# A change to a kernel

A Trainium2 kernel in raw Bass. Each change is traced through the code before it is run; then its result is given, and at the end why.

## The inputs

From the reference program:

~~~python
D_MODEL = 1024
BATCH = 1
SEQ = 512
DEPTH = 2
GRID_W = 64
CTX_LEN = 256
MIX_WIDTH = D_MODEL
NA_HEADS = 6
NA_HEAD_DIM = 64
NA_WIDTH = NA_HEADS * NA_HEAD_DIM
NA_WIN_H = 8
NA_WIN_W = 16
NA_QBLOCK = 16
NA_STRIP = NA_QBLOCK + NA_WIN_W
DIFF_HEADS = 4
DIFF_QK_DIM = 48
DIFF_V_DIM = 2 * DIFF_QK_DIM
DIFF_WIDTH = DIFF_HEADS * DIFF_V_DIM
DIFF_QBLOCK = 128
ROPE_BASE = 10000.0
CONV_WIDTH = MIX_WIDTH - NA_WIDTH - DIFF_WIDTH
CONV_TAPS = 31
COL_SPLITS = (NA_WIDTH, NA_WIDTH, DIFF_WIDTH, DIFF_WIDTH,
              NA_WIDTH, NA_WIDTH, DIFF_WIDTH, DIFF_WIDTH,
              CONV_WIDTH, CONV_WIDTH, CONV_WIDTH)
IN_COLS = 4 * NA_WIDTH + 4 * DIFF_WIDTH + 3 * CONV_WIDTH
EPS = 1e-6
NEG_INF = -1e30
CHUNK = 64
NORM_EPS = 1e-6
FFN_HALF = 0.5
D_FF = 2816
A_HEAD_DIM = 64
A_WIDTH = D_MODEL // 2
A_HEADS = A_WIDTH // A_HEAD_DIM
W_LORA = 64
A_LORA = 64
G_LORA = 128
GN_EPS = 64e-5
A_PROJ = 3 * A_WIDTH + W_LORA + A_LORA + G_LORA
B_WIDTH = D_MODEL // 2
B_BLOCKS = 8
def setup_inputs(seed=0):
    out = dict(first_inputs(seed))
    for name, value in second_inputs(seed + 1).items():
        if name != "x":
            out[name + "_2"] = value
    return out
def setup_inputs(seed=0):
    import zlib
    import numpy as np
    out = dict(_drawn_inputs(seed))
    spreads = {}
    factors = {'na_rpb': 8.0,
     'diff_lq1': 3.847,
     'diff_lk1': 3.18,
     'conv_b': 3.907,
     'conv_ln_b': 6.978,
     'l0_k_k_2': 34.151,
     'l0_k_a_2': 4.872,
     'l0_lnx_b_2': 5.23,
     'l0_gate_a_b_2': 8.0,
     'l0_gate_x_b_2': 8.0,
     'l0_ffn2_post_g_2': 3.397,
     'l1_ffn1_post_g_2': 3.596,
     'l1_ffn2_pre_g_2': 3.256,
     'l1_ffn2_post_g_2': 4.622,
     'l1_mix_post_g_2': 3.031}
    for name, (base, spread) in spreads.items():
        noise = np.random.default_rng([zlib.crc32(name.encode()), seed]).standard_normal(out[name].shape)
        drawn = base * np.exp(spread * noise) if base else spread * noise
        out[name] = __import__('jax').numpy.asarray(drawn.astype(out[name].dtype))
    for name, factor in factors.items():
        out[name] = (out[name] * factor).astype(out[name].dtype)
    return out
~~~

## The kernel

This version passes the check below. Parts that the changes do not touch are left out, as marked.

~~~python
import itertools
import math
from contextlib import ExitStack
import numpy as np
import concourse.bass as bass
from concourse import mybir
P = 128
D = 1024
DT = D // P
T = 512
TC = 256
TA = T + TC
# ... lines 13 to 17 left out
DF_HEADS, DF_QK = 4, 48
DF_V = 2 * DF_QK
# ... lines 20 to 29 left out
HD = 64
CH = 128
NCH = T // CH
# ... lines 33 to 55 left out
    at, out = 0, {}
# ... lines 57 to 111 left out
    def sig(self, name, *event, by=1):
        if name not in self.sems:
            self.sems[name] = self.new("s_" + name)
        self.count[name] = self.count.get(name, 0) + by
        self.latest = (self.sems[name], self.count[name])
        if event:
            self.value[event] = self.latest
        return self.sems[name], by
    def also(self, *event):
        self.value[event] = self.latest
    def at(self, *event):
        return self.value[event] if self.final else (None, 0)
    def last(self):
        return self.latest
# ... lines 126 to 128 left out
    def wait_ge(self, sem, value):
        if self.final and self.reached.get(id(sem), 0) < value:
            self.reached[id(sem)] = value
            self.e.wait_ge(sem, value)
class Mute:
    def then_inc(self, sem, by):
        return self
# ... lines 136 to 140 left out
def build(nc, ins, out_dram):
# ... lines 142 to 144 left out
    X_AXIS = mybir.AxisListType.X
    ADD, SUB, MUL, MAX = ALU.add, ALU.subtract, ALU.mult, ALU.max
    ctx = ExitStack()
    with ctx:
# ... lines 149 to 151 left out
        sig, also, at, last = counts.sig, counts.also, counts.at, counts.last
# ... lines 153 to 164 left out
        psum = ctx.enter_context(nc.psum_tensor("banks", [P, 4096], f32))
        banks = [psum[:, 512 * i:512 * i + 512] for i in range(8)]
# ... lines 167 to 239 left out
        def round_weights(q, e, n, more=None):
            while q.w <= ahead(n, more):
                m = q.w
                q.w += 1
                if order[m][2]:
                    k = split_no[m]
                    slot, before = slots[k]
# ... lines 247 to 265 left out
        def mm(e, out, lhsT, rhs, first, stop):
            return e.matmul(out, lhsT, rhs, start=first, stop=stop, skip_group_check=True)
# ... lines 268 to 277 left out
        class Squares:
# ... lines 279 to 286 left out
            def square(self, q, e, s, j, src):
                w = src.shape[-1]
                c0 = self.spans[s][1][0]
                if self.on_pe:
# ... lines 291 to 293 left out
                    e.activation(self.slot_at(i)[:, 0:w], src, ACT.Square).then_inc(
                        *sig("square", *self.tag, "square", s, j))
                    return
                if j == 0:
                    e.activation(self.acc[:, c0:c0 + w], src, ACT.Square).then_inc(*sig("square", *self.tag, "square", s, j))
# ... lines 299 to 305 left out
                e.activation(self.slot_at(i)[:, 0:w], src, ACT.Square).then_inc(*sig("square", *self.tag, "square", s, j))
# ... lines 307 to 333 left out
            def root(self, q, e, s):
# ... lines 335 to 337 left out
                e.activation(rs, banks[self.bank0 + s][:, 0:c1 - c0], ACT.Ln, scale=1.0 / D, bias=eps).then_inc(
                    *sig("log_square", *self.tag, "log", s))
                q.wait_ge(*last())
                e.activation(rs, rs, ACT.Exp, scale=-0.5).then_inc(*sig("rstd", *self.tag, "rstd", s))
        class Norm:
# ... lines 343 to 362 left out
            def act(self, q, e):
                for s in range(len(spans(self.total))):
                    for i, j, c0, c1 in self.each(s):
                        q.wait_ge(*at(self.tag, "full", i))
                        e.activation(h_hi[:, j, c0:c1], self.full[i % 3][:, 0:c1 - c0], ACT.Identity,
                                     bias=self.shift(j, s)).then_inc(*sig("h_hi", self.tag, "hi", i))
# ... lines 369 to 407 left out
        class Unscaled:
# ... lines 409 to 413 left out
            def act(self, q, e, j):
                q.wait_ge(*at(*self.x_event(0, j)))
                e.activation(g_hi[:, j, :], X(j, 0), ACT.Identity, scale=self.gain(j)).then_inc(
# ... lines 417 to 565 left out
        class ToTokens:
# ... lines 567 to 597 left out
            def act(self, q, e, by_columns=None):
                for i, (m, s, c0, c1, u, bank) in enumerate(self.groups):
# ... lines 600 to 606 left out
                    e.activation(out, bank, ACT.Copy).then_inc(*sig("evicted_act", "evicted", u))
# ... lines 608 to 706 left out
        class Split:
            def __init__(self, tag, tiles):
                self.tag, self.tiles = tag, tiles
            def hi(self, q, e, i):
                hi, lo, src = self.tiles[i]
                e.activation(hi, src, ACT.Copy).then_inc(*sig("z_hi", self.tag, "z hi", i))
# ... lines 713 to 728 left out
        class Ffn:
# ... lines 730 to 760 left out
            def act(self, q, e):
                for half, (project, out) in enumerate(self.halves):
                    for m, s, c0, c1, u, bank in project.each():
                        round_weights(q, e, project.pieces[m])
                        if m % 2:
# ... lines 766 to 772 left out
                            e.activation(self.a_hi[:, j, :], a, ACT.Copy).then_inc(*sig("a_hi", self.tag, "a hi", half, j))
# ... lines 774 to 813 left out
        class Modulation:
# ... lines 815 to 820 left out
            def begin_act(self, q, e):
# ... lines 822 to 826 left out
                for l in range(DEPTH):
                    e.activation(lam_cols[l][:, 0:2], banks[7][:, 2 * l:2 * l + 2], ACT.Exp).then_inc(
                        *sig("mod_exp", "lambda exp", l))
            def begin_pe(self, q, e, norm):
                q.wait_ge(*at("products"))
                mm(e, banks[7][:, 0:4], ones[0:DF_QK, :], self.prod[0:DF_QK], True, True).then_inc(
# ... lines 833 to 850 left out
            def begin_dve(self, q, e):
                e.memset(self.cond, 0.0).then_inc(*sig("mod_step", "cond zero"))
                for l in range(DEPTH):
                    e.tensor_tensor(self.prod[0:DF_QK, 2 * l:2 * l + 2], col(f"lq{l}", 0, 2, DF_QK),
                                    col(f"lk{l}", 0, 2, DF_QK), MUL).then_inc(*sig("mod_step", "products"))
# ... lines 856 to 887 left out
            def round_pe(self, q, e, i):
# ... lines 889 to 891 left out
                for k in (2 * turn, 2 * turn + 1):
                    q.wait_ge(*at("raw", piece_no["w_mod", 8 * n + k]))
# ... lines 894 to 924 left out
        class NaStage:
            KEYS = (0, GRID_W, 3 * GRID_W, 4 * GRID_W)
            TILES = ((0, 1), (4, 5), (5, 6), (2, 3))
            def __init__(self, l, total, place, mix, norm, mod):
                self.l, self.total, self.mix, self.tag, self.mod = l, total, mix, f"na{l}", mod
                self.norm = norm
                self.kT, self.qT, self.v = place.take(3, TA), place.take(3, TA), place.take(9, NA_W)
                self.s = [place.take(2, T) for _ in range(3)]
                self.pt = [place.take(2, T) for _ in range(2)]
                side = mix[:, 3:9, :].rearrange("p a b -> p (a b)")
                self.bias = [side[:, i * 1536:(i + 1) * 1536].rearrange("p (i b n) -> p i b n", i=2, b=3)
# ... lines 936 to 938 left out
                self.k_of = Project(names(0), P, norm, TA)
                self.v_of = ByColumns(Project(names(1), P, norm, TA), self.v, [self.s[n][:, 0, :] for n in range(2)])
                self.g_of = Project(names(5), P, norm, total)
                self.q_of = Project(names(4), P, norm, total)
                self.steps = [(p, b) for p in range(3) for b in range(5 if total == TA else 4)]
# ... lines 944 to 948 left out
            def st(self, k):
                return stat[:, 16 * (k % 4):16 * (k % 4) + 16]
# ... lines 951 to 972 left out
            def scores_pe(self, q, e, k):
# ... lines 974 to 976 left out
                for part in range(2):
                    for i in range(2):
                        h = slice(64 * i, 64 * i + 64)
                        if b < 4:
                            keys = (T, TA) if part else (self.KEYS[b], self.KEYS[b] + 256)
                            queries = slice(b * P, (b + 1) * P)
                        else:
                            keys, queries = (T, TA), slice(T + part * P, T + (part + 1) * P)
                        t = mm(e, self.bank(k, i)[:, 256 * part:256 * part + 256], self.qT[h, p, queries],
                               self.kT[h, p, keys[0]:keys[1]], True, True)
                t.then_inc(*sig("na_scores", self.tag, "s", k))
            def turn_pe(self, q, e, k):
                p, b = self.steps[k]
                q.wait_ge(*at(self.tag, "diag", k))
                for i in range(2):
                    if k:
                        q.wait_ge(*at(self.tag, "copied", k - 1, i))
# ... lines 994 to 997 left out
            def values_pe(self, q, e, k):
                p, b = self.steps[k]
                q.wait_ge(*at(self.tag, "copied", k, 0))
                q.wait_ge(*at(self.tag, "copied", k, 1))
# ... lines 1002 to 1006 left out
                for j, n in enumerate(tiles):
                    for i in range(2):
                        c = b * P if b < 4 else j // 2 * P
                        t = mm(e, banks[6][64 * i:64 * i + 64, c:c + P], self.v[:, n, (2 * p + i) * 64:(2 * p + i + 1) * 64],
                               self.pt[k % 2][:, i, j * P:(j + 1) * P], j == 0 or (b == 4 and j == 2),
                               j == 3 or (b == 4 and j == 1))
                t.then_inc(*sig("na_values", self.tag, "o", k))
            def act(self, q, e):
                for m, s, c0, c1, u, bank in self.k_of.each():
# ... lines 1016 to 1018 left out
                    e.activation(out if s else self.by_columns(out), bank if s else self.by_rows(bank), ACT.Copy).then_inc(
                        *sig("evicted_act", "evicted", u))
                self.v_of.act(q, e, by_columns=self)
                for m, s, c0, c1, u, bank in self.g_of.each():
                    round_weights(q, e, self.g_of.pieces[m])
                    q.wait_ge(*at("projected", u))
                    e.activation(self.mix[:, m, c0:c1], bank, ACT.Silu).then_inc(*sig("evicted_act", "evicted", u))
# ... lines 1026 to 1032 left out
            def copy(self, q, e, k, i):
# ... lines 1034 to 1036 left out
                out = self.pt[k % 2][:, i, :]
                if i == 0:
                    e.activation(out, banks[4], ACT.Copy).then_inc(*sig("na_copied_act", self.tag, "copied", k, 0))
                else:
                    e.tensor_copy(out, banks[5]).then_inc(*sig("na_copied_dve", self.tag, "copied", k, 1))
            def exp_act(self, q, e, k):
                p, b = self.steps[k]
                st = self.st(k)
                for i in range(2):
# ... lines 1046 to 1049 left out
                    for u in range(2):
# ... lines 1051 to 1053 left out
                        e.activation(s[:, c], src[:, c], ACT.Exp, bias=st[:, n:n + 1],
                                     accum_out=st[:, 8 + 2 * i + u:9 + 2 * i + u]).then_inc(
# ... lines 1056 to 1074 left out
            def max_dve(self, q, e, k):
                p, b = self.steps[k]
                st = self.st(k)
                q.wait_ge(*at(self.tag, "s", k))
                if b == 0:
                    q.wait_ge(*at(self.tag, "bias", p))
                for i in range(2):
                    bank = self.bank(k, i)
                    if b < 4:
                        if k >= 3:
                            q.wait_ge(*at(self.tag, "turned", k - 3, i))
                        e.tensor_tensor_reduce(self.s[k % 3][:, i, 0:256], bank[:, 0:256],
                                               self.bias[p % 2][:, i, (0, 1, 1, 2)[b], :], 1.0, NEG, ADD, MAX,
                                               st[:, 2 * i:2 * i + 1]).then_inc(*sig("softmax"))
                        e.reduce_max(st[:, 2 * i + 1:2 * i + 2], bank[:, 256:512], X_AXIS).then_inc(*sig("softmax"))
                        q.wait_ge(*last())
                        e.tensor_scalar(st[:, 4 + 2 * i:5 + 2 * i], st[:, 2 * i:2 * i + 1], st[:, 2 * i + 1:2 * i + 2], -1.0,
                                        MAX, MUL).then_inc(*sig("softmax", self.tag, "max", k, i))
                    else:
                        e.reduce_max(st[:, 2 * i:2 * i + 2], bank.rearrange("p (u n) -> p u n", u=2), X_AXIS).then_inc(
                            *sig("softmax"))
                        q.wait_ge(*last())
                        e.tensor_scalar(st[:, 4 + 2 * i:6 + 2 * i], st[:, 2 * i:2 * i + 2], -1.0, None, MUL).then_inc(
                            *sig("softmax", self.tag, "max", k, i))
            def sums_dve(self, q, e, k):
                p, b = self.steps[k]
                st = self.st(k)
                q.wait_ge(*at(self.tag, "exp", k, 0))
                q.wait_ge(*at(self.tag, "exp", k, 1))
                if b < 4:
                    both = st[:, 8:12].rearrange("p (i u) -> p i u", i=2)
                    e.tensor_tensor(st[:, 0:2], both[:, :, 0], both[:, :, 1], ADD).then_inc(*sig("softmax"))
                    q.wait_ge(*last())
                    e.reciprocal(st[:, 12:14], st[:, 0:2]).then_inc(*sig("softmax"))
                else:
                    e.reciprocal(st[:, 12:16], st[:, 8:12]).then_inc(*sig("softmax"))
# ... lines 1111 to 1113 left out
                for n in range(2 if b < 4 else 4):
                    at4 = 2 * n if b < 4 else n
                    e.tensor_scalar(self.diag[k % 2][:, at4, :], ident, st[:, 12 + n:13 + n], None, MUL).then_inc(
                        *sig("softmax", self.tag, "diag", k))
            def out_dve(self, q, e, k):
# ... lines 1119 to 1125 left out
                else:
                    m = self.mix[:, p, T:TA]
                    e.tensor_tensor(m, banks[6][:, 0:TC], m, MUL).then_inc(*sig("na_out", self.tag, "out", k))
            def fetch_bias(self, q, e, p):
                if p == 2:
                    q.wait_ge(*at(self.tag, "max", self.steps.index((0, 3)), 1))
                e.dma_start(self.bias[p % 2].rearrange("p i b n -> p (i b n)"), ins[f"rpb{self.l}"][p]).then_inc(
                    *sig(f"rpb{p % 2}", self.tag, "bias", p, by=16))
            def pool(self, q, e):
                for p in range(2):
                    q.wait_ge(*at(self.norm.tag, "lo", (len(spans(TA))) * DT - 1))
# ... lines 1137 to 1141 left out
        class LateStage:
            def __init__(self, l, total, place, mix, norm, mod):
                self.l, self.total, self.mix, self.tag, self.mod = l, total, mix, f"late{l}", mod
                self.kd, self.qd = place.take(4, TA), place.take(4, TA)
# ... lines 1146 to 1149 left out
                self.raw = [place.take(T) for _ in range(2)]
# ... lines 1151 to 1155 left out
                self.k_of = Project(names(2), P, norm, TA)
                self.v_of = ToTokens(Project(names(3), P, norm, TA), self.v, self.raw)
                self.q_of = Project(names(6), P, norm, total)
                self.g_of = Project(names(7), DF_V, norm, total)
                place = Area(h_at)
                self.p1, self.p2 = [place.take(TA) for _ in range(2)], [place.take(TA) for _ in range(2)]
                self.pt = [place.take(TA) for _ in range(2)]
                self.o_sb, self.o_sq = [place.take(DF_V) for _ in range(2)], place.take(DF_V)
# ... lines 1164 to 1166 left out
                two = total == TA
                self.taps_at = (10, 6, 4, 2, 4) if two else (10, 6, 4, 4, 2)
                self.ln_at = {"mean": 1, "square": (1, 3), "sum": (2, 4), "root": (2, 4), "silu": 6} if two else {
                    "mean": 0, "square": (0,), "sum": (1,), "root": (1,), "silu": 2}
# ... lines 1171 to 1176 left out
            def conv_act(self, q, e):
                k = 0
                for project, m, piece, s, c0, c1, u, bank in self.conv_parts():
                    round_weights(q, e, project.pieces[piece])
                    if 2 <= m < 4:
# ... lines 1182 to 1184 left out
                        e.activation(self.raw[k % 2][:, 0:c1 - c0], bank, ACT.Sigmoid).then_inc(
                            *sig("evicted_act", "evicted", u))
                        k += 1
                    if m >= 4:
                        q.wait_ge(*at("projected", u))
                        e.activation(self.mix[:, 3 + m, c0:c1], bank, ACT.Silu).then_inc(
                            *sig("evicted_act", "evicted", u))
            def conv_dve(self, q, e):
# ... lines 1193 to 1195 left out
                for project, m, piece, s, c0, c1, u, bank in self.conv_parts():
# ... lines 1197 to 1201 left out
                    elif m < 4:
                        uu = self.u[:, m - 2, a:a + n]
                        q.wait_ge(*at("evicted", u))
                        e.tensor_tensor(uu, uu, self.raw[k % 2][:, 0:n], MUL).then_inc(
# ... lines 1206 to 1214 left out
            def rot_pe(self, q, e, project, name, i, m, s):
# ... lines 1216 to 1220 left out
                mm(e, banks[6], C("rot"), self.raw[i % 2], True, True).then_inc(
                    *sig("rotated", self.tag, name, "rot", i))
            def rope_pe(self, q, e, project, name):
# ... lines 1224 to 1226 left out
                    i = groups.index((m, s))
                    for r in todo:
                        if i and r[1:] == groups[i - 1]:
                            self.rot_pe(q, e, project, name, *r)
                project.pe(q, e, behind)
                for r in todo:
                    if r[1:] == groups[-1]:
# ... lines 1234 to 1239 stand in the diff
                    for t in self.v_of.all_turns()[-2:]:
                        q.wait_ge(*at("turned", t))
                for m, s, c0, c1, u, bank in project.each():
# ... lines 1243 to 1255 stand in the diff
                    if i >= 2:
                        q.wait_ge(*at(self.tag, name, "rope", i - 2))
                    elif name == "q":
                        q.wait_ge(*at(self.tag, "k", "rope", 3))
                    e.tensor_tensor(self.tmp[i % 2], banks[6], C("sin"), MUL).then_inc(
                        *sig("rope_sin", self.tag, name, "sin", i))
                    beside(i)
            def rope_pool(self, q, e, project, name, dst):
                for n in project.pieces:
                    rest_of_weights(q, e, n)
                    for i, m, s in self.rotated(project):
                        if project.pieces[m] != n:
                            continue
                        d = dst[:, m, 0:T]
                        q.wait_ge(*at("evicted", project.group(m, s)))
                        e.tensor_tensor(d, self.raw[i % 2], C("cos"), MUL).then_inc(
# ... lines 1272 to 1276 left out
            def keys(self, k):
                return TC if self.steps[k][1] >= 4 else TA
            def scores(self, k):
                return psum[:, 1536 * (k % 2):1536 * (k % 2) + 1536].rearrange("p (w n) -> p w n", w=2)
            def st(self, k):
                return stat[:, 16 * (k % 4):16 * (k % 4) + 16]
            def pe(self, q, e, drain):
# ... lines 1284 to 1298 left out
                for s, *_ in self.ln_parts():
                    q.wait_ge(*at(self.tag, "ln root", s))
# ... lines 1301 to 1320 left out
            def scores_pe(self, q, e, k):
                h_, i = self.steps[k]
                c = slice(i * P, (i + 1) * P)
                s = self.scores(k)
                if k >= 2:
                    q.wait_ge(*at(self.tag, "exp", k - 2, 1))
                local = self.keys(k) == TA
                for parts in zip((512, 0, 256), (256, 512, 0)) if local else ((0, 0),):
                    for w, a in enumerate(parts):
                        if w and local and a == 0:
                            q.wait_ge(*at(self.tag, "s shared", k))
                        r, keys = slice(64 * w, 64 * w + 64), a - 256 if a else T
                        t = mm(e, s[:, w, a:a + 256], self.qd[r, h_, c], self.kd[r, h_, keys:keys + 256], True, True)
# ... lines 1334 to 1336 left out
            def turn_pe(self, q, e, k):
                p = self.p1[k % 2]
                q.wait_ge(*at(self.tag, "p", k))
                if k >= 2:
                    q.wait_ge(*at(self.tag, "fin", k - 2))
                if k:
                    q.wait_ge(*at(self.tag, "copied", k - 1, 0))
                for j in range(2):
# ... lines 1345 to 1352 stand in the diff
            def values_pe(self, q, e, k):
                h_, i = self.steps[k]
# ... lines 1355 to 1366 stand in the diff
                    q.wait_ge(*at(self.tag, "copied", k + 1, 0))
                if k:
                    q.wait_ge(*at(self.tag, "fin", k - 1))
                turned(e, banks[7][0:DF_V, 0:P], self.o_sb[k % 2]).then_inc(*sig("diff_back", self.tag, "back", k))
            def act(self, q, e, out_piece, drain):
                self.conv_act(q, e)
                self.rope_act(q, e, self.k_of, "k", self.kd)
# ... lines 1374 to 1378 left out
                for g, (m, s, c0, c1, u, bank) in enumerate(self.g_of.each()):
                    round_weights(q, e, self.g_of.pieces[m])
                    q.wait_ge(*at("projected", u))
                    e.activation(self.mix[0:96, 3 + m, c0:c1], bank, ACT.Silu).then_inc(
                        *sig("evicted_act", "evicted", u))
# ... lines 1384 to 1386 left out
                for k in range(self.n + 3):
                    if k >= 3:
                        self.root_act(q, e, k - 3)
                    if 2 <= k < self.n + 2:
                        self.copy_act(q, e, k - 2)
                    if k < self.n:
                        self.exp_act(q, e, k)
# ... lines 1394 to 1401 stand in the diff
                e.activation(st[:, 11:12], st[:, 10:11], ACT.Exp, scale=-0.5).then_inc(
                    *sig("diff_root", self.tag, "o root", k))
            def copy_act(self, q, e, k):
                if k >= 2:
                    q.wait_ge(*at(self.tag, "values", k - 2))
                q.wait_ge(*at(self.tag, "turned", k, 0))
                e.activation(self.pt[k % 2][:, 0:TC], banks[7][:, 0:TC], ACT.Copy).then_inc(
                    *sig("diff_copied", self.tag, "copied", k, 0))
                if self.keys(k) == TA:
                    q.wait_ge(*at(self.tag, "turned", k, 1))
                    e.activation(self.pt[k % 2][:, TC:TA], banks[6], ACT.Copy).then_inc(
                        *sig("diff_copied", self.tag, "copied", k, 1))
            def exp_act(self, q, e, k):
                st, n = self.st(k), self.keys(k)
                q.wait_ge(*at(self.tag, "max", k))
# ... lines 1417 to 1424 stand in the diff
                    for m in range(2):
                        yy, uu = self.y[:, m, 0:self.n_y], self.u[:, m, k:k + self.n_y]
                        w = col(f"conv_w{self.l}", m * TAPS + k)
                        if k == 0:
                            e.tensor_scalar(yy, uu, w, col(f"conv_b{self.l}", m), MUL, ADD).then_inc(
                                *sig("taps", self.tag, "tap", m, 0))
                        else:
# ... lines 1432 to 1434 left out
            def dve(self, q, e, drain):
# ... lines 1436 to 1443 left out
                self.rope_dve(q, e, self.k_of, "k", some(self.taps_at[2]))
                self.v_of.dve(q, e, some(self.taps_at[3]))
                self.mod_dve(q, e, 2)
                self.rope_dve(q, e, self.q_of, "q", some(self.taps_at[4]))
                for _ in taps:
                    pass
                self.ln_dve(q, e)
# ... lines 1451 to 1458 stand in the diff
                        self.max_dve(q, e, k)
                    if 1 <= k <= self.n:
                        self.combine_dve(q, e, k - 1)
# ... lines 1462 to 1477 stand in the diff
                q.wait_ge(*at(self.tag, "back", k))
                e.scalar_tensor_tensor(m, banks[7][0:DF_V, 0:P], lam_cols[self.l][0:DF_V, 0:1], m, MUL, MUL).then_inc(
                    *sig("diff_fin", self.tag, "fin", k))
# ... lines 1481 to 1489 stand in the diff
                p1, p2 = self.p1[k % 2][:, 0:n], self.p2[k % 2][:, 0:n]
                q.wait_ge(*at(self.tag, "exp", k, 1))
                e.reciprocal(st[:, 6:8], st[:, 4:6]).then_inc(*sig("softmax"))
                q.wait_ge(*last())
                e.scalar_tensor_tensor(st[:, 8:9], st[:, 4:5], lam_cols[self.l][:, 3:4], st[:, 7:8], MUL, MUL).then_inc(
                    *sig("softmax"))
                q.wait_ge(*last())
                e.scalar_tensor_tensor(p1, p2, st[:, 8:9], p1, MUL, ADD).then_inc(*sig("softmax", self.tag, "p", k))
# ... lines 1498 to 1509 left out
            def ln_squares(self, s, w):
                return [self.ln_sq[m][:, 0:w] if s == 0 else self.ln_sq[1][:, m * TC:m * TC + w] for m in range(2)]
# ... lines 1512 to 1529 left out
            def ln_act(self, q, e, g):
                eps = const[:, CONSTS["eps"][0]:CONSTS["eps"][0] + 1]
                for s, c0, c1, w, a in self.ln_parts():
                    if g == self.ln_at["root"][s]:
# ... lines 1534 to 1537 left out
                        e.activation(rs, banks[4 + s][:, 0:w], ACT.Ln, scale=1.0 / CONV_W, bias=eps).then_inc(
                            *sig("ln_act"))
                        q.wait_ge(*last())
                        e.activation(rs, rs, ACT.Exp, scale=-0.5).then_inc(*sig("ln_act", self.tag, "ln root", s))
                    if g == self.ln_at["square"][s]:
                        for m in range(2):
# ... lines 1544 to 1546 left out
                            e.activation(self.ln_squares(s, w)[m], self.y[:, m, a:a + w], ACT.Square).then_inc(
# ... lines 1548 to 1550 left out
            def ln_silu(self, q, e):
                for s, c0, c1, w, a in self.ln_parts():
                    for m in range(2):
                        yy = self.y[:, m, a:a + w]
                        q.wait_ge(*at(self.tag, "ln scaled", s, m))
                        e.activation(yy, yy, ACT.Silu, bias=col(f"ln_b{self.l}", m)).then_inc(
                            *sig("ln_act", self.tag, "ln silu", s, m))
            def ln_dve(self, q, e):
# ... lines 1559 to 1564 left out
                for s, c0, c1, w, a in self.ln_parts():
                    q.wait_ge(*at(self.tag, "ln root", s))
# ... lines 1567 to 1578 left out
        class FirstLayer:
            LAST, EARLY = 6, (0, 1, 2, 3, 4, 5, 7, 8)
            def __init__(self, l, total, x_event, mod):
                self.l, self.total, self.mod, self.tag = l, total, mod, f"layer{l}"
                base = Area(mod_end)
                mix = base.take(9, TA)
                self.norm = Norm(self.tag, TA, lambda j, s: gs[l][:, j, s:s + 1], lambda j, s: mods[l][:, j, s:s + 1],
                                 x_event, Area(mod_end + 4 * 3 * TA), on_pe=l > 0)
# ... lines 1587 to 1618 left out
            def begin_dve(self, q, e):
                self.mod.begin_dve(q, e)
                q.wait_ge(*at("scale", 0))
# ... lines 1622 to 1677 left out
        class EvenMixer:
# ... lines 1679 to 1681 left out
            def __init__(self, x_event):
# ... lines 1683 to 1717 left out
                self.root = self.side[0]
# ... lines 1719 to 1785 left out
            def bank_free(self, q, *key):
# ... lines 1787 to 1793 left out
                keys, i = list(of), of[key] - n
                if i >= 0:
                    q.wait_ge(*at(self.tag, "left", *keys[i]))
# ... lines 1797 to 1922 left out
            def keys_pe(self, q, e, c):
                q.wait_ge(*at(self.tag, "k decayed", 3))
                for i in range(3):
                    src, dst = self.tok(i, c)
# ... lines 1927 to 2083 left out
            def early_act(self, q, e, i):
                if i == 7:
                    q.wait_ge(*at(self.tag, "shifted in", 0))
                    e.activation(self.lo_t[0:64], self.pa[0:64, 12, 1:T + 1], ACT.Tanh).then_inc(*sig("rwkv_step"))
                    e.activation(self.lo_t[64:128], self.pa[64:128, 12, 1:T + 1], ACT.Copy).then_inc(
# ... lines 2089 to 2092 left out
                if i in (9, 10):
                    for p in (0, 1) if i == 9 else (2, 3):
                        q.wait_ge(*at(self.tag, "made", "w", p))
                        e.activation(self.wt[:, p, :, 1:CH + 1], self.by_chunk(self.bank("w", p)), ACT.Sigmoid,
                                     bias=col("w0", p)).then_inc(*sig("rwkv_left_act", self.tag, "left", "w", p))
                        q.wait_ge(*at(self.tag, "made", "a", p))
                        e.activation(self.at_[:, p, :], self.bank("a", p), ACT.Sigmoid, bias=col("a0", p)).then_inc(
                            *sig("rwkv_left_act", self.tag, "left", "a", p))
                    for p in (0, 1) if i == 9 else (2, 3):
                        q.wait_ge(*at(self.tag, "kk raw", p))
                        e.activation(self.side[p], self.kk[:, p, :], ACT.Square).then_inc(
                            *sig("rwkv_step", self.tag, "kk square", p))
                if i == 12:
                    q.wait_ge(*at(self.tag, "made", "kk"))
                    e.activation(self.root, self.bank("kk"), ACT.Sqrt).then_inc(
                        *sig("rwkv_left_act", self.tag, "left", "kk"))
            RATE = math.exp(-0.5)
            def decay_act(self, q, e, p):
# ... lines 2111 to 2114 left out
                e.activation(self.tot[:, p, 0:NCH], self.wt[:, p, :, CH // 2], ACT.Exp, scale=-self.RATE).then_inc(
                    *sig("rwkv_step"))
                for c in range(NCH):
                    e.activation(dec[:, c, :], self.wt[:, p, c, :], ACT.Exp, scale=-self.RATE,
                                 bias=self.tot[:, p, 2 * NCH + c:2 * NCH + c + 1]).then_inc(
                        *sig("rwkv_step", self.tag, "decay", p))
            def inverse_act(self, q, e, p):
# ... lines 2122 to 2125 left out
                for c in range(NCH):
                    e.activation(inv[:, c, :], self.wt[:, p, c, 1:CH + 1], ACT.Exp, scale=self.RATE,
                                 bias=self.tot[:, p, 3 * NCH + c:3 * NCH + c + 1]).then_inc(
                        *sig("rwkv_step", self.tag, "inverse", p))
                q.wait_ge(*at(self.tag, "decay", p))
                e.activation(self.tot[:, p, NCH:2 * NCH], dec[:, :, CH], ACT.Copy).then_inc(
                    *sig("rwkv_step", self.tag, "whole", p))
            def softplus_act(self, q, e):
# ... lines 2134 to 2137 left out
                e.activation(c8[:, 0:4], c8[:, 0:4], ACT.Exp, scale=-1.0).then_inc(*sig("rwkv_step"))
                q.wait_ge(*last())
                e.activation(c8[:, 0:4], c8[:, 0:4], ACT.Ln, bias=ones[:, 0:1]).then_inc(
                    *sig("rwkv_step", self.tag, "softplus"))
            def tokens_act(self, q, e, c):
                for i in range(3):
                    src, dst = self.tok(i, c)
                    q.wait_ge(*at(self.tag, "made", "tok", c, i))
                    e.activation(dst, self.bank("tok", c, i), ACT.Copy).then_inc(
                        *sig("rwkv_left_act", self.tag, "left", "tok", c, i))
            def chunk_act(self, q, e, c, beside):
                for n_l in range(1, 7):
                    for g in range(2):
                        q.wait_ge(*at(self.tag, "made", "t1", c, n_l, g))
                        e.activation(self.t1_m[:, 4 * g:4 * g + 4, :],
                                     self.bank("t1", c, n_l, g).rearrange("p (n b) -> p n b", n=4), ACT.Copy).then_inc(
# ... lines 2154 to 2160 left out
                for odd in range(2):
                    q.wait_ge(*at(self.tag, "made", "rhs", c, odd))
                    e.activation(self.rhs[:, 256 * odd:256 * odd + 256], self.bank("rhs", c, odd)[:, 0:256],
                                 ACT.Copy).then_inc(*sig("rwkv_left_act", self.tag, "left", "rhs", c, odd))
                next(beside, None)
                q.wait_ge(*at(self.tag, "made", "sa", c))
                e.activation(self.sa, self.bank("sa", c), ACT.Copy).then_inc(
                    *sig("rwkv_left_act", self.tag, "left", "sa", c))
                q.wait_ge(*at(self.tag, "made", "y", c))
                e.activation(self.pa[:, 8:12, 1 + c * CH:1 + (c + 1) * CH],
                             self.bank("y", c).rearrange("p (a b) -> p a b", a=4), ACT.Copy).then_inc(
                    *sig("rwkv_left_act", self.tag, "left", "y", c))
            def square_act(self, q, e, c):
                q.wait_ge(*at(self.tag, "left", "mean", c))
                e.activation(self.in_pairs(self.rhs), self.y_of(c), ACT.Square).then_inc(
                    *sig("rwkv_step", self.tag, "y square", c))
            def root_act(self, q, e, c):
# ... lines 2178 to 2180 left out
                e.activation(self.sa, self.bank("var", c), ACT.Ln, scale=1.0 / HD, bias=gn_eps).then_inc(
                    *sig("rwkv_left_act", self.tag, "left", "var", c))
                q.wait_ge(*last())
                e.activation(self.sa, self.sa, ACT.Exp, scale=-0.5).then_inc(*sig("rwkv_step", self.tag, "y rstd", c))
            def rglru_act(self, q, e):
                tm = self.pa[:, 13, 1:T + 1]
                for p in range(4):
# ... lines 2188 to 2193 left out
                    for g, bias, out in ((0, "ga_b", self.a_t), (1, "gx_b", self.u_t)):
# ... lines 2195 to 2197 left out
                        e.activation(out, banks[6 + g], ACT.Sigmoid, bias=col(bias, p)).then_inc(
# ... lines 2199 to 2201 left out
                    e.activation(tm, self.a_t, ACT.Tanh, scale=-1.0).then_inc(*sig("rglru_act", self.tag, "tanh a", p))
                    q.wait_ge(*last())
                    e.activation(self.a_t, self.a_t, ACT.Exp).then_inc(*sig("rglru_act", self.tag, "exp a", p))
# ... lines 2205 to 2211 left out
                    e.activation(tm, gb, ACT.Square).then_inc(*sig("rglru_act", self.tag, "gb square", p))
# ... lines 2213 to 2215 left out
                    e.activation(tm, tm, ACT.Tanh, scale=math.sqrt(2.0 / math.pi)).then_inc(
# ... lines 2217 to 2272 left out
            def early_dve(self, q, e, i):
# ... lines 2274 to 2290 left out
                if i == 12:
                    q.wait_ge(*at(self.tag, "left", "kk"))
                    e.tensor_scalar(self.root, self.root, 1e-12, None, MAX).then_inc(*sig("rwkv_dve"))
                    q.wait_ge(*last())
                    e.reciprocal(self.root, self.root).then_inc(*sig("rwkv_dve", self.tag, "kk rstd"))
# ... lines 2296 to 2543 left out
        class StickBreaking:
# ... lines 2545 to 2612 left out
            def scores_pe(self, q, e, h, j):
                b0, tile, part = 64 * (h % 2), h // 2, self.PLACE[j][0]
                before = h - (3 if part == 1 else 2)
# ... lines 2616 to 2682 left out
            def dve(self, q, e):
                self.norm.scaled(q)
                for m, s, c0, c1, u, bank in self.qk_of.each():
                    x, scale = self.qk[:, m, :], HD ** -0.5 if m < 8 else 1.0
# ... lines 2687 to 2741 left out
            def before(self, e, v):
# ... lines 2743 to 2854 left out
        at, n = CONSTS[name]
# ... lines 2856 to 2894 left out
        at = np.clip(q - WIN_W // 2, 0, GRID_W - WIN_W)
# ... lines 2896 to 2901 left out
    I = {k: np.asarray(v) for k, v in inp.items()}
# ... lines 2903 to 2907 left out
        at, n = COLUMNS[name]
# ... lines 2909 to 2924 left out
        for g, at in IN_PIECE.items():
# ... lines 2926 to 2978 left out
    at = 0
# ... lines 2980 to 2996 left out
~~~

## The check

Each version is built for the chip and then run in the instruction-level simulator with its race detector on. The run must end, and the outputs must be finite and agree with the reference within bounds. A version can fail by a data race, a semaphore race, a deadlock, NaN or inf, wrong values, a read of memory that it has not written, or a refusal by the build. The simulator fills memory that was never written with NaN and refuses most reads of bytes that still belong to an earlier tile.

## Change 1, to the kernel above

~~~diff
--- before.py
+++ after.py
@@ -1234,6 +1234,7 @@
                         self.rot_pe(q, e, project, name, *r)
             def rope_act(self, q, e, project, name, dst):
                 which = {(m, s): i for i, m, s in self.rotated(project)}
+                scale = DF_QK ** -0.5 if name == "q" else 1.0
                 if name == "k":
                     q.wait_ge(*at(self.tag, "glu", 2 * len(spans(self.total)) - 1))
                 else:
@@ -1243,13 +1244,15 @@
                     round_weights(q, e, project.pieces[m])
                     q.wait_ge(*at("projected", u))
                     if c0 >= T:
-                        e.activation(dst[:, m, c0:c1], bank, ACT.Copy).then_inc(*sig("evicted_act", "evicted", u))
+                        e.activation(dst[:, m, c0:c1], bank, ACT.Copy, scale=scale).then_inc(
+                            *sig("evicted_act", "evicted", u))
                     else:
                         i = which[m, s]
                         if i >= 2:
                             q.wait_ge(*at(self.tag, name, "rot", i - 2))
                             q.wait_ge(*at(self.tag, name, "cos", i - 2))
-                        e.activation(self.raw[i % 2], bank, ACT.Copy).then_inc(*sig("evicted_act", "evicted", u))
+                        e.activation(self.raw[i % 2], bank, ACT.Copy, scale=scale).then_inc(
+                            *sig("evicted_act", "evicted", u))
             def rope_dve(self, q, e, project, name, beside):
                 for i, m, s in self.rotated(project):
                     q.wait_ge(*at(self.tag, name, "rot", i))
@@ -1345,8 +1348,9 @@
                     t = turned(e, banks[7][:, j * P:(j + 1) * P], p[:, j * P:(j + 1) * P])
                 t.then_inc(*sig("diff_turned", self.tag, "turned", k, 0))
                 if self.keys(k) == TA:
-                    if k:
-                        q.wait_ge(*at(self.tag, "o", k - 1))
+                    before = [j for j in range(k) if self.keys(j) == TA]
+                    if before:
+                        q.wait_ge(*at(self.tag, "copied", before[-1], 1))
                     for j in range(4):
                         t = turned(e, banks[6][:, j * P:(j + 1) * P], p[:, (2 + j) * P:(3 + j) * P])
                     t.then_inc(*sig("diff_turned", self.tag, "turned", k, 1))
@@ -1355,12 +1359,14 @@
                 n = self.keys(k) // P
                 for half in range(n // 4 + 1):
                     q.wait_ge(*at(self.tag, "copied", k, half))
-                if k:
-                    q.wait_ge(*at(self.tag, "o", k - 1))
+                if k >= 2:
+                    q.wait_ge(*at(self.tag, "normed", k - 2))
                 for j in range(n):
-                    t = mm(e, banks[6][:, 0:DF_V], self.pt[k % 2][:, j * P:(j + 1) * P],
+                    t = mm(e, self.o_bank(k), self.pt[k % 2][:, j * P:(j + 1) * P],
                            self.v[:, 4 + j if j < 2 else j - 2, h_ * DF_V:(h_ + 1) * DF_V], j == 0, j == n - 1)
                 t.then_inc(*sig("diff_values", self.tag, "values", k))
+            def o_bank(self, k):
+                return banks[7][:, TC + k % 2 * P:TC + k % 2 * P + DF_V]
             def back_pe(self, q, e, k):
                 q.wait_ge(*at(self.tag, "normed", k))
                 if k + 1 < self.n:
@@ -1394,8 +1400,9 @@
                     drain(q, e, k - self.n)
             def root_act(self, q, e, k):
                 st = self.st(k)
-                q.wait_ge(*at(self.tag, "o", k))
-                e.activation(self.o_sq, self.o_sb[k % 2], ACT.Square, accum_out=st[:, 9:10]).then_inc(*sig("diff_root"))
+                q.wait_ge(*at(self.tag, "values", k))
+                e.activation(self.o_sq, self.o_bank(k), ACT.Square, scale=st[:, 6:7], accum_out=st[:, 9:10]).then_inc(
+                    *sig("diff_root"))
                 q.wait_ge(*last())
                 e.activation(st[:, 10:11], st[:, 9:10], ACT.Ln, scale=1.0 / DF_V, bias=eps).then_inc(*sig("diff_root"))
                 q.wait_ge(*last())
@@ -1417,8 +1424,8 @@
                 if k >= 2:
                     q.wait_ge(*at(self.tag, "turned", k - 2, self.keys(k - 2) // TA))
                 for w, p in enumerate((self.p1[k % 2], self.p2[k % 2])):
-                    e.activation(p[:, 0:n], self.scores(k)[:, w, 0:n], ACT.Exp, scale=DF_QK ** -0.5,
-                                 bias=st[:, 2 + w:3 + w], accum_out=st[:, 4 + w:5 + w]).then_inc(
+                    e.activation(p[:, 0:n], self.scores(k)[:, w, 0:n], ACT.Exp, bias=st[:, 2 + w:3 + w],
+                                 accum_out=st[:, 4 + w:5 + w]).then_inc(
                         *sig("diff_exp", self.tag, "exp", k, w))
             def taps(self, q, e):
                 for k in range(TAPS):
@@ -1451,8 +1458,6 @@
                 self.mod_dve(q, e, 3)
                 self.ln_gated(q, e)
                 for k in range(self.n + 4):
-                    if 3 <= k < self.n + 3:
-                        self.o_dve(q, e, k - 3)
                     if k >= 4:
                         self.fin_dve(q, e, k - 4)
                     if k < self.n:
@@ -1462,16 +1467,12 @@
                     if 3 <= k < self.n + 3:
                         self.norm_dve(q, e, k - 3)
                     drain(q, e, k - self.n)
-            def o_dve(self, q, e, k):
-                q.wait_ge(*at(self.tag, "values", k))
+            def norm_dve(self, q, e, k):
+                q.wait_ge(*at(self.tag, "o root", k))
                 if k >= 2:
                     q.wait_ge(*at(self.tag, "back", k - 2))
-                e.tensor_scalar(self.o_sb[k % 2], banks[6][:, 0:DF_V], self.st(k)[:, 6:7], None, MUL).then_inc(
-                    *sig("diff_o", self.tag, "o", k))
-            def norm_dve(self, q, e, k):
-                o = self.o_sb[k % 2]
-                q.wait_ge(*at(self.tag, "o root", k))
-                e.tensor_scalar(o, o, self.st(k)[:, 11:12], None, MUL).then_inc(*sig("diff_o", self.tag, "normed", k))
+                e.tensor_scalar(self.o_sb[k % 2], self.o_bank(k), self.st(k)[:, 6:7], self.st(k)[:, 11:12], MUL,
+                                MUL).then_inc(*sig("diff_o", self.tag, "normed", k))
             def fin_dve(self, q, e, k):
                 h_, i = self.steps[k]
                 m = self.mix[0:DF_V, 3 + h_, i * P:(i + 1) * P]
@@ -1481,9 +1482,7 @@
             def max_dve(self, q, e, k):
                 st = self.st(k)
                 q.wait_ge(*at(self.tag, "s", k))
-                e.reduce_max(st[:, 0:2], self.scores(k)[:, :, 0:self.keys(k)], X_AXIS).then_inc(*sig("softmax"))
-                q.wait_ge(*last())
-                e.tensor_scalar(st[:, 2:4], st[:, 0:2], -DF_QK ** -0.5, None, MUL).then_inc(
+                e.reduce_max(st[:, 2:4], self.scores(k)[:, :, 0:self.keys(k)], X_AXIS, negate=True).then_inc(
                     *sig("softmax", self.tag, "max", k))
             def combine_dve(self, q, e, k):
                 st, n = self.st(k), self.keys(k)
~~~

### Trace

1. The diff, hunk by hunk.
- `rope_act`: adds `scale` (48^-0.5 for "q", else 1.0) to both Copy evictions, into `dst[:, m, c0:c1]` and `self.raw[i % 2]`.
- `turn_pe`: the second half, in bank 6, waits on "copied" half 1 of the last wide step instead of "o" of k-1.
- `values_pe`: the output moves from `banks[6][:, 0:96]` to `o_bank(k)`, and the wait becomes "normed" k-2. `o_bank` is bank 7, columns 256-351 (even k) or 384-479 (odd k).
- `root_act`: squares `o_bank(k)` directly with `scale=st[:, 6:7]`, after "values" k.
- `exp_act`: drops its scale.
- `dve`: `o_dve` and event "o" are removed. `norm_dve` reads `o_bank(k)` with two pointer scalars.
- `max_dve`: one `reduce_max(..., negate=True)` into `st[:, 2:4]`.

2. Is the score scale still applied exactly once? For q, the columns below T go through `raw`, and "cos" and "rot" are both linear in it, so `qd` is scaled. Columns T and above are scaled directly. Keys get 1.0. The score matmul then yields scaled scores, the negated maximum is the bias, and Exp runs at scale 1. The values close. An ACTIVATE takes an immediate scale, as the Trainium skill's ScalarE page states. Whether the builder's `reduce_max` accepts `negate` is not visible, and no printed line opposes it.

3. Are the `st` columns written in time? Max writes 2:4, the exps write 4:6, combine writes 6:8 and 8, and root writes 9, 10 and 11. Root(k) on ACT reads column 6 after "values" k. Values waited on "copied", which waited on "turned", which waited on "p" k, which DVE signals after the reciprocal. The chain orders the read. Reuse four steps later: combine(k+4) overwrites column 6 in DVE trip k+5; norm(k) ran after "o root" k, and fin(k) in trip k+4 waits on "back" k, whose `back_pe` waited on "normed" k. Closed.

4. Are the two output slots safe by bytes? Values(0) uses columns 256-351, values(1) 384-479 and values(2) 256-351 again. Values(2) waits on "normed" 0, and norm(0) itself waited on "o root" 0, so both readers have finished. The highest column is 479, below 512. `o_sb[k % 2]` keeps its wait on "back" k-2, and `back_pe` waits on "normed" k. By bytes nothing is open.

5. Are the accumulation bits safe in the shared bank? The `start` of a group clears bits over the whole bank and its quadrants. The n matmuls of values(k) are issued in one loop with no turn between them, and TensorE matmuls complete in program order. A later `start` leaves finished data in place. Closed.

6. Can bank 6 be overwritten early? In wide steps its remaining printed diff-stage writer is `turn_pe` half 1 and its reader is `copy_act` half 1. The new wait names that reader for the most recent wide step. At k = 0 there was no wait before either. Whether left-out lines still look up the late stage's "o" cannot be seen.

7. Can the new waits form a cycle? Norm(k) in DVE trip k+3 needs root(k), the first item of ACT trip k+3, which needs values(k). Values(k) needs copied(k) from ACT trip k+2 and normed(k-2) from DVE trip k+1. Fin(k-1) opens DVE trip k+3 and needs back(k-1), which needs normed(k-1) from trip k+2 and copied(k,0) from ACT trip k+2. All come earlier. The removed `o_dve` was not needed by anything that remains. No cycle.

8. Operands: Square reads PSUM with an SBUF pointer scale. `tensor_scalar` reads one PSUM tensor and two fp32 pointer scalars from the same tensor `stat`. Output is SBUF. Legal.

9. Which engines now touch bank 7 together? Its printed diff-stage users are now:
- `turn_pe` half 0, PE write of columns 0:256;
- `copy_act` half 0, ACT read of 0:256;
- `back_pe`, PE write of 0:128;
- `fin_dve`, DVE read of 0:128;
- `values_pe`, PE write of 256 and up;
- `root_act`, ACT read of 256 and up;
- `norm_dve`, DVE read of 256 and up.

Before the change only the first four used it in these steps, and their waits formed one line: turn(k+1), copied(k+1,0), back(k), fin(k), turn(k+2).

10. Is the PE order known well enough? The old turn(k+1) half 1 waited on "o" k, which needs values(k), so in the unchanged PE program values(k) precedes turn(k+1) for wide steps. Back(k) waits on copied(k+1,0), so it follows turn(k+1). Between turn(k) and turn(k+1) therefore lie back(k-1) and values(k), in an order that the left-out lines decide.

11. Does anything keep turn(k+1) away from root(k)? Take k = 1. Values(1) completes and releases root(1) on ACT, which reads bank 7 columns 384-479. PE later reaches turn(2), whose bank 7 half waits on "p" 2, "fin" 0 and "copied" 1 half 0. P(2) comes in DVE trip 3 and fin(0) opens trip 4; neither depends on root(1). So PE can write bank 7 columns 0:256 while ACT reads 384-479 of the same bank on the same partitions. No wait orders the pair.

12. Is there a second pair? Back(0) releases fin(0), a DVE read of bank 7, partitions 0-95. Values(1) waits only on copied(1,0) and copied(1,1), as k < 2 gives no "normed" wait. If back(0) stands before values(1) in the PE queue, values(1) can write during fin(0). If it stands after, back(0) can write columns 0:128 while ACT squares `o_bank(1)`, because its waits are normed(0) and copied(1,0). Root(1) against fin(0) is a further ACT/DVE pair with no wait between them. Each k from 1 on repeats this.

13. Do disjoint columns excuse it? The Trainium skill's PSUM page says no: two engines on one bank and 32-partition quadrant at the same time raise `PSUM_COLLISION`, at disjoint columns and for two reads as well, and semaphores must guard by bank and quadrant. All of these accesses cover at least quadrants 0-2. The removed code avoided this by keeping the value output in bank 6, serialised by "o". The printed lines do not show whether the simulator's detector works by bank or by bytes. By bytes, steps 3 to 6 found no race.

14. Weighing. Arithmetic, slot reuse, statistics columns and wait cycles close. The one fault is that bank 7 is shared by PE, ACT and DVE with nothing ordering them at bank level, from the second step of the late stage on. The check counts a PSUM bank conflict as a data race, so that is the likeliest first failure. The doubt is the detector's granularity. If it goes by bytes, the riskiest access, the write of `o_bank(k)`, is closed by the wait on "normed" k-2.

Verdict before the run: it fails with a data race (chance of passing: 45 in 100).

### Result

The version failed with a data race.

~~~text
PsumBankConflict: PSUM bank conflict (core 0): Activation READ(banks) and the earlier PE WRITE(banks) both use PSUM bank 7, partitions 0-31, and nothing orders them: the earlier instruction is PE instruction #2104 and engine Activation is only synchronized with PE instructions through #2102.
Prior Instruction I-3698 :  PE Matmult out=[dt.float32@banks_set+3712:[[4096, 128], [1, 128]]] in=[dt.float32@const_set:[[2178, 128], [1, 128]], dt.float32@area47_96_set+128:[[768, 128], [1, 128]]] start_tensor_calc=True stop_tensor_calc=True is_transpose=True tile_size=(128, 128) tile_position=(0, 0)  update:S[s_diff_turned]++1
Current Instruction I-22925 : ACT Activation wait:S[s_diff_values]>=1 out=[dt.float32@area54_103_set:[[96, 128], [1, 96]], dt.float32@small_set+265:[[480, 128], [1, 1]]] in=[dt.float32@banks_set+3840:[[4096, 128], [1, 96]], 0, dt.float32@small_set+262:[[480, 128], [1, 1]], 0] func=ActivationFunctionType.Square  update:S[s_diff_root]++1
~~~

## Trying a fix

Step 11: Activation's Square at +3840 is `root_act(0)`; PE #2104 at +3712 is `turn_pe(1)`, outside the synchronization through #2102. Bank 6 must hold outputs, guarded by "normed" k-1; `norm_dve` must take `o_dve`'s place before `max_dve`, lest that wait likely deadlock. This also closes step 12's pairs.

~~~diff
--- before.py
+++ after.py
@@ -1349,7 +1349,6 @@
                 t.then_inc(*sig("diff_turned", self.tag, "turned", k, 0))
                 if self.keys(k) == TA:
-                    before = [j for j in range(k) if self.keys(j) == TA]
-                    if before:
-                        q.wait_ge(*at(self.tag, "copied", before[-1], 1))
+                    if k:
+                        q.wait_ge(*at(self.tag, "normed", k - 1))
                     for j in range(4):
                         t = turned(e, banks[6][:, j * P:(j + 1) * P], p[:, (2 + j) * P:(3 + j) * P])
@@ -1360,6 +1359,6 @@
                 for half in range(n // 4 + 1):
                     q.wait_ge(*at(self.tag, "copied", k, half))
-                if k >= 2:
-                    q.wait_ge(*at(self.tag, "normed", k - 2))
+                if k:
+                    q.wait_ge(*at(self.tag, "normed", k - 1))
                 for j in range(n):
                     t = mm(e, self.o_bank(k), self.pt[k % 2][:, j * P:(j + 1) * P],
@@ -1367,5 +1366,5 @@
                 t.then_inc(*sig("diff_values", self.tag, "values", k))
             def o_bank(self, k):
-                return banks[7][:, TC + k % 2 * P:TC + k % 2 * P + DF_V]
+                return banks[6][:, 0:DF_V]
             def back_pe(self, q, e, k):
                 q.wait_ge(*at(self.tag, "normed", k))
@@ -1459,4 +1458,6 @@
                 self.ln_gated(q, e)
                 for k in range(self.n + 4):
+                    if 3 <= k < self.n + 3:
+                        self.norm_dve(q, e, k - 3)
                     if k >= 4:
                         self.fin_dve(q, e, k - 4)
@@ -1465,6 +1466,4 @@
                     if 1 <= k <= self.n:
                         self.combine_dve(q, e, k - 1)
-                    if 3 <= k < self.n + 3:
-                        self.norm_dve(q, e, k - 3)
                     drain(q, e, k - self.n)
             def norm_dve(self, q, e, k):
~~~

Bank 7 returns to its four ordered users. In bank 6, "normed" k-1 follows both readers of the value output, so the next turn or value matmul cannot meet them. The new risk is a deadlock: that wait now also needs `root_act`, which stands behind the previous ACT trip and its `drain`. With `norm_dve` first in its trip, it needs only `values_pe` k-1 and earlier steps on the printed lines. A drain in left-out lines remains the main doubt. Chance of passing: 86 in 100.

The patched version passed the check.

The run confirms the cause on bank 7, in the simulator, not on a chip. The patch cures it: product and both readers move to bank 6 behind "normed" k-1. It gives up the two output slots, the wait on "copied" in `turn_pe` and the wait on "normed" k-2 in `values_pe`. "Bank 6 must hold outputs" is too strong: bank 7 with waits between all its users would also do. The likely deadlock guesses at left-out PE order; moving `norm_dve` was not tested alone. The try is wrong that `norm_dve` then needs only `values_pe` k-1 and earlier steps. For step k-1 it stands behind `max_dve` k+1 in the DVE queue, and `root_act` k-1 stands behind `exp_act` k+1 in the ACT queue. So the scores of k+1 must come before the PE instruction that waits on "normed" k-1. The left-out PE lines decide that order, and the pass agrees with it.

## Why change 1 failed

The checker counts by bank and partition quadrant, and the PSUM skill page gives the same rule. Before the change the value product stood in `banks[6][:, 0:DF_V]`. `o_dve` evacuated it, later PE writers waited on "o", and ACT squared `o_sb` in SBUF. After it, `turn_pe(1)` writes bank 7 after waiting only on "p" 1 and "copied" 0 half 0, and neither follows the read of that bank by `root_act(0)`. A chip would be harmed when the accesses overlap: that page reports `PSUM_COLLISION` and wrong reads, even at disjoint columns. Not run there.

The trace in hindsight. The forecast was right, by the right cause. Steps 9, 11 and 13 decided it. Step 14 is false where it says "from the second step of the late stage on": the reported reader is root(0), in the first step. Step 11 worked k = 1, although the same argument already holds at k = 0.

Step 10 inferred the PE order although the queue lines are left out; the message fits it. The result settles the doubt of step 13: the detector works by bank. The pairs of step 12 were not reported. The patched version lacks them, since the values and the reads of `root_act` and `norm_dve` leave bank 7 for bank 6, where "normed" orders them before the next PE write.

To carry over. When a change moves a matmul output into free columns of a PSUM bank that other steps use, list every access to that bank and quadrant and find a wait, direct or through a chain, between each two accesses by different engines, starting from the first step; disjoint columns do not separate them.
